# A change to a kernel

A Trainium2 kernel in raw Bass. Each change is traced through the code before it is run; then its result is given, and at the end why.

## The inputs

From the reference program:

~~~python
D_MODEL = 1024
BATCH = 1
SEQ = 1024
DEPTH = 2
QBLOCK = 128
WINDOW = 128
EPS = 1e-6
ROPE_THETA = 10000.0
MLA_HEADS = D_MODEL // 128
MLA_Q_RANK = D_MODEL // 4
MLA_KV_RANK = D_MODEL // 8
MLA_NOPE = 64
MLA_ROPE = 32
MLA_V = 64
SWA_HEADS = D_MODEL // 128
SWA_KV_HEADS = SWA_HEADS // 4
SWA_HEAD_DIM = 64
FOX_HEADS = D_MODEL // 64
FOX_HEAD_DIM = 64
FOX_WIDTH = FOX_HEADS * FOX_HEAD_DIM
FORGET_BIAS_INIT = 2.0
EVEN_WIDTH = MLA_HEADS * MLA_V + SWA_HEADS * SWA_HEAD_DIM
EVEN_SPLITS = (MLA_Q_RANK, MLA_KV_RANK, MLA_ROPE, SWA_HEADS * SWA_HEAD_DIM,
               SWA_KV_HEADS * SWA_HEAD_DIM, SWA_KV_HEADS * SWA_HEAD_DIM, EVEN_WIDTH)
ODD_SPLITS = (FOX_WIDTH, FOX_WIDTH, FOX_WIDTH, FOX_HEADS, FOX_WIDTH)
N_EVEN = (DEPTH + 1) // 2
N_ODD = DEPTH // 2
DEPTH_2 = 1
MIX_WIDTH = D_MODEL
MLSTM_WIDTH = D_MODEL // 2
MLSTM_HEADS = 4
MLSTM_HEAD_DIM = MLSTM_WIDTH // MLSTM_HEADS
CHUNK = 64
CONV_WIDTH = 4
POOL_WIDTH = MIX_WIDTH - MLSTM_WIDTH
MEM_LEN = 256
def setup_inputs(seed=0):
    out = dict(first_inputs(seed))
    for name, value in second_inputs(seed + 1).items():
        if name != "x":
            out[name + "_2"] = value
    return out
def setup_inputs(seed=0):
    import zlib
    import numpy as np
    out = dict(_drawn_inputs(seed))
    spreads = {}
    factors = {'e_g_in': 3.056,
     'e_g_q_a': 8.0,
     'e_g_kv_a': 8.0,
     'e_sinks': 36.514,
     'b_i_2': 64.0,
     'head_norm_g_2': 4.912,
     'router_bias_2': 2.912,
     'ln_moe_b_2': 2.853,
     'o_g_in': 8.0,
     'o_b_f': 5.364,
     'pool_scale_2': 3.677}
    for name, (base, spread) in spreads.items():
        noise = np.random.default_rng([zlib.crc32(name.encode()), seed]).standard_normal(out[name].shape)
        drawn = base * np.exp(spread * noise) if base else spread * noise
        out[name] = __import__('jax').numpy.asarray(drawn.astype(out[name].dtype))
    for name, factor in factors.items():
        out[name] = (out[name] * factor).astype(out[name].dtype)
    return out
~~~

## The kernel

This version passes the check below. Parts that the changes do not touch are left out, as marked.

~~~python
from contextlib import ExitStack
import concourse.bass as bass
from concourse import mybir
F32 = mybir.dt.float32
BF16 = mybir.dt.bfloat16
I32 = mybir.dt.int32
U32 = mybir.dt.uint32
ALU = mybir.AluOpType
ACT = mybir.ActivationFunctionType
AXX = mybir.AxisListType.X
MUL, ADD, SUB, MAX, MIN = ALU.mult, ALU.add, ALU.subtract, ALU.max, ALU.min
S = 1024
# ... lines 13 to 42 left out
KW = 256
class Event:
    def __init__(self, sem, base=0):
        self.sem, self.base, self.n = sem, base, 0
    def block(self, n):
        at = self.n
        self.n += n
        return at
    def again(self, n=0):
        at = self.block(n)
        return Event(self.sem, self.base + at)
# ... lines 54 to 60 left out
    def wait_ge(self, event, value):
        if value > self.seen.get(id(event), 0):
            self.eng.wait_ge(event.sem, event.base + value)
            self.seen[id(event)] = value
# ... lines 65 to 72 left out
def program(nc, x, positions, e_g_in, e_w_in, e_g_q_a, e_w_q_up, e_g_kv_a, e_w_kv_up, e_sinks, e_w_out,
# ... lines 74 to 78 left out
    with ctx:
# ... lines 80 to 83 left out
        PS = ctx.enter_context(nc.psum_tensor("banks", [128, 4096], F32))
# ... lines 85 to 103 left out
        HT = area(32 * KW).rearrange("p (k s) -> p k s", k=8)
# ... lines 105 to 107 left out
        XB = [area(4 * KW) for _ in range(3)]
# ... lines 109 to 115 left out
        def bank(b, n=1):
            return PS[:, 512 * b:512 * (b + n)]
        def cols(buf, t):
            return buf[:, :, 128 * t:128 * t + 128]
        def tiled(buf, k):
            return buf.rearrange("p (k c) -> p k c", k=k)
# ... lines 122 to 127 left out
        def mm(o, a, b, start, stop):
            return pe.matmul(o, a, b, start=start, stop=stop)
# ... lines 130 to 146 left out
        w_g2 = tiled(weights("gates of swa", 2, 1), 8)
# ... lines 148 to 163 left out
        P = Waits(pe)
# ... lines 165 to 294 left out
        def pe_entry():
            P.wait_ge(d_c, 16)
            for i in range(NT + 2):
# ... lines 298 to 304 left out
                if 1 <= i <= NT:
# ... lines 306 to 311 left out
                    for k in range(NK):
                        m = mm(bank(6 + t % 2)[:, 0:416], HT[:, k, 128 * t:128 * t + 128], wA[:, k, :], k == 0, k == 7)
# ... lines 314 to 327 left out
        def act_entry():
            act_entry_squares(0)
            act_entry_squares(1)
            for i in range(NT + 2):
# ... lines 332 to 339 left out
                if i < NT:
                    C.wait_ge(x_turned, 2 * i + 1)
                    act.activation(HT[:, 0:4, 128 * i:128 * i + 128], tiled(bank(4), 4), ACT.Copy).then_inc(ht_a.sem, 1)
# ... lines 343 to 352 left out
        def dve_entry():
# ... lines 354 to 358 left out
            for i in range(NT + 3):
# ... lines 360 to 369 left out
                if i < NT:
                    V.wait_ge(x_turned, 2 * i + 2)
                    vec.tensor_copy(HT[:, 4:8, 128 * i:128 * i + 128], tiled(bank(5), 4)).then_inc(ht_v.sem, 1)
# ... lines 373 to 482 left out
        at8 = [stats(8) for _ in range(6)]
# ... lines 484 to 585 left out
        def dve_pairs(st, largest, gate, gate_ready, filler):
            for s in range(st.n + 2):
                if s < st.n:
                    largest(s)
                if 1 <= s <= st.n:
                    i = s - 1
                    p, t, a8 = i // 8, i % 8, at8[i % 6]
                    V.wait_ge(ex_done, st.ex + 2 * i + 2)
                    vs(vec.reciprocal(a8[:, 4:6], a8[:, 2:4]))
# ... lines 595 to 598 left out
                    vec.tensor_tensor(tiled(st.GR[:, i % 4, :], 2), tiled(gate(p, t), 2),
                                      a8[:, 4:6].rearrange("p (h c) -> p h c", c=1).to_broadcast([128, 2, 64]),
# ... lines 601 to 617 left out
        def act_gate(src, u, free):
            C.wait_ge(gate_done, free)
            act.activation(GE[u % 2][:, 0:128], src, ACT.Tanh, scale=0.5).then_inc(f_a.sem, 1)
        def dve_gate(dst, src, u, f):
            V.wait_ge(f_a, f)
            vec.scalar_tensor_tensor(dst, GE[u % 2][:, 0:128], 1.0, src, ADD, MUL).then_inc(gate_done.sem, 1)
        GT = [tiled(XB[0], 8), tiled(XB[1], 8)]
# ... lines 625 to 637 left out
        def pe_mla_unit(q, u):
# ... lines 639 to 641 left out
            else:
                landed(P, "gates of mla")
                for k in range(NK):
                    m = mm(mla_bank(q, u)[:, 0:128], HT[:, k, 128 * n:128 * n + 128], w_g1[:, k, 128 * q:128 * q + 128],
# ... lines 646 to 663 left out
        def act_mla_unit(q, u):
# ... lines 665 to 672 left out
            else:
                act_gate(zb[:, 0:128], 8 * q + n, mla.g + 8 * q + n - 1)
        def act_mla_filler(s):
            if s < 24:
                for u in MLA_STEPS[s % 8]:
                    act_mla_unit(s // 8 + 1, u)
        def dve_mla_unit(q, u):
            kind, n = MLA_UNITS[u]
            if kind == "g":
                dve_gate(GT[q % 2][:, n, :], mla_bank(q, u)[:, 0:128], 8 * q + n, mla.fa + 10 * q + u + 1)
        def dve_mla_filler(s):
            if s < 24:
                for u in MLA_STEPS[s % 8]:
                    dve_mla_unit(s // 8 + 1, u)
        def pe_mla_scores(s):
            p, t = s // 8, s % 8
            n = 128 * (t + 1)
            P.wait_ge(f_a, mla.fa + 10 * p + 5)
            for h in range(2):
                P.wait_ge(ex_done, mla.ex + 2 * s - 1 + h)
                sc = bank(2 * h, 2)
                for b in range(0, n, 512):
                    w = min(512, n - b)
                    mm(sc[:, b:b + w], QT8[0:96, 2 * p + h, 128 * t:128 * t + 128], KA[2 * (p % 2) + h][0:96, b:b + w], True,
                       b + w != n)
                mm(sc[:, n - 128:n], identb[:, :], maskq[:, :], False, True).then_inc(s_done.sem, 1)
        def pe_mla():
            for u in range(4, 10):
                pe_mla_first(u)
            meet(P, queries_over)
            P.wait_ge(f_a, mla.fa + 9)
            P.wait_ge(gate_done, mla.g + 7)
            pe_pairs(mla, pe_mla_scores, lambda p, h, b: VM[:, b, 64 * (2 * p + h):64 * (2 * p + h) + 64], pe_mla_filler)
        def act_mla_exponentials(s):
            n, a8 = 128 * (s % 8 + 1), at8[s % 6]
            for h in range(2):
                C.wait_ge(mx_done, mla.mx + 2 * s + h + 1)
                if 2 * s + h >= 3:
                    i, h_ = divmod(2 * s + h - 3, 2)
                    mla.turned(C, ("p", i, h_, i % 8 // 4))
                act.activation(mla.weights(s, h)[:, 0:n], bank(2 * h, 2)[:, 0:n], ACT.Exp, bias=a8[:, h:h + 1],
                               accum_out=a8[:, 2 + h:3 + h]).then_inc(ex_done.sem, 1)
        def act_mla():
            meet(C, queries_over)
            for u in range(10):
                act_mla_unit(0, u)
            act_pairs(mla, act_mla_exponentials, act_mla_filler)
        def dve_mla_largest(s):
            n, a8 = 128 * (s % 8 + 1), at8[s % 6]
            for h in range(2):
                V.wait_ge(s_done, mla.s + 2 * s + h + 1)
                vec.tensor_reduce(a8[:, h:h + 1], bank(2 * h, 2)[:, 0:n], AXX, MAX, negate=True).then_inc(mx_done.sem, 1)
        def dve_mla():
            meet(V, queries_over)
            for u in range(10):
                dve_mla_unit(0, u)
            dve_pairs(mla, dve_mla_largest, lambda p, t: GT[p % 2][:, t, :], lambda p, t: mla.g + 8 * p + t + 1, dve_mla_filler)
        KS = [scr(0, 1024), scr(4, 1024)]
        VS = tiled(scr(8, 1024), 8)
        QS = [scr(12, 1024), scr(16, 1024)]
        SW = [scr(20 + 2 * i, 512) for i in range(4)]
        PW = [scr(28 + 2 * i, 512) for i in range(8)]
        GRS = [tiled(scr(44, 512), 4), tiled(XB[2][:, 512:1024], 4)]
        GRTS = scr(46, 512)
        DM = CST[:, C_DM:C_DM + 256]
        sw_added, sw_max, sw_exp = event("window_masked"), event("window_max"), event("window_exponentials")
        sw_turned, sw_out, sw_pv, sw_gated = event("window_turned"), event("window_turned_out"), event("window_values"), event("window_gated")
        ws_done, sw_gr = event("window_scores"), event("window_gates_by_sums")
        for e in (sw_added, sw_max, sw_exp, ws_done, sw_gr):
            e.block(32)
        for e in (sw_pv, sw_gated):
            e.block(8)
        sw_turned.block(40)
        sw_out.block(40)
        swa_f, swa_fa, swa_g = f_pe.block(50), f_a.block(50), gate_done.block(32)
        swa_over = over(sw_gated, sw_out, f_a, gate_done, sw_turned, sw_pv)
        SWA_FIRST = [("k", 0, 0), ("k", 0, 1)] + [("v", 0, t) for t in range(8)] + [("q", 0, 0), ("q", 0, 1)]
        SWA_STEPS = [[("g", s // 8, s % 8)] + ([("q", s // 8 + 1, s % 8 // 5)] if s < 24 and s % 8 in (2, 5) else []) for s in range(32)]
        SWA_UNITS = SWA_FIRST + [u for step in SWA_STEPS for u in step]
        def swa_gates(n):
# ... lines 753 to 759 stand in the diff
            if kind == "k":
                for k in range(NK):
                    m = mm(bank(b), w_skv[:, k, 0:128], HT[:, k, 512 * j:512 * j + 512], k == 0, k == 7)
            elif kind == "v":
                for k in range(NK):
                    m = mm(bank(b)[:, 0:128], HT[:, k, 128 * j:128 * j + 128], w_skv[:, k, 128:256], k == 0, k == 7)
            elif kind == "q":
                landed(P, "queries of swa")
                for k in range(NK):
                    m = mm(bank(b), w_sq[:, k, 128 * q:128 * q + 128], HT[:, k, 512 * j:512 * j + 512], k == 0, k == 7)
# ... lines 770 to 776 stand in the diff
            C.wait_ge(f_pe, swa_f + SWA_UNITS.index(unit) + 1)
            if kind == "k":
                for g in range(2):
                    for h in range(2):
                        m = act.activation(KS[g][64 * h:64 * h + 64, 512 * j:512 * j + 512],
                                           bank(b)[64 * g:64 * g + 64, :], ACT.Copy)
                m.then_inc(f_a.sem, 1)
            elif kind == "v":
                act.activation(VS[:, j, :], bank(b)[:, 0:128], ACT.Copy, scale=0.5).then_inc(f_a.sem, 1)
            elif kind == "q":
# ... lines 787 to 798 stand in the diff
                swa_turn["p", s - 1] = len(swa_turn)
            if s >= 6 and s % 4 == 2:
                swa_turn["o", s // 4 - 1] = len(swa_turn)
        def swa_steps(s):
            return SWA_STEPS[s] if s < 32 else []
        def pe_swa():
            meet(P, mla_over)
            landed(P, "keys of swa")
            for n, unit in enumerate(SWA_FIRST):
                pe_swa_unit(unit, 6 + n % 2, n - 1)
            for s in range(32 + 3):
                if s < 32:
                    p, t = s // 8, s % 8
                    lo = 128 if t == 0 else 0
                    k0 = 128 * t - 128 + lo
                    sc = bank(2 * (s % 2), 2)
                    P.wait_ge(sw_added, s - 1)
                    P.wait_ge(f_a, swa_fa + swa_queries(p))
                    for h in range(2):
                        m = mm(sc[:, 512 * h + lo:512 * h + 256], QS[p % 2][64 * h:64 * h + 64, 128 * t:128 * t + 128],
                               KS[p // 2][64 * h:64 * h + 64, k0:k0 + 256 - lo], True, True)
                    m.then_inc(ws_done.sem, 1)
                if s >= 5 and s % 4 == 1:
                    g = s // 4 - 1
                    p = g // 2
                    P.wait_ge(sw_out, swa_turn["p", s - 2] + 1)
                    P.wait_ge(sw_gated, g)
                    for i in range(4 * g, 4 * g + 4):
                        t = i % 8
                        blocks = [1] if t == 0 else [0, 1]
                        for c in blocks:
                            for h in range(2):
                                m = mm(bank(6)[64 * h:64 * h + 64, 128 * (i % 4):128 * (i % 4) + 128],
                                       VS[:, t - 1 + c, 64 * (p // 2):64 * (p // 2) + 64],
# ... lines 833 to 839 stand in the diff
                    tb, sw3 = bank(4 + k % 2), tiled(SW[i % 4], 2)
                    P.wait_ge(sw_exp, i + 1)
                    P.wait_ge(sw_out, k - 1)
                    for h in range(2):
                        for c in ([1] if i % 8 == 0 else [0, 1]):
                            m = tr(tb[:, 256 * h + 128 * c:256 * h + 128 * c + 128], sw3[:, h, 128 * c:128 * c + 128])
                    m.then_inc(sw_turned.sem, 1)
                for unit in swa_steps(s)[1:]:
                    pe_swa_unit(unit, 7, SWA_UNITS.index(unit))
                if s >= 6 and s % 4 == 2:
                    g = s // 4 - 1
                    k = swa_turn["o", g]
                    P.wait_ge(sw_gr, 4 * g + 4)
                    P.wait_ge(sw_out, k - 1)
                    for m_ in range(4):
                        m = tr(bank(4 + k % 2)[:, 128 * m_:128 * m_ + 128], GRS[g % 2][:, m_, :])
                    m.then_inc(sw_turned.sem, 1)
        def act_swa():
            meet(C, mla_over)
            for n, unit in enumerate(SWA_FIRST):
                act_swa_unit(unit, 6 + n % 2)
            for s in range(32 + 3):
                if s < 32:
                    lo = 128 if s % 8 == 0 else 0
                    sw3, a8 = tiled(SW[s % 4], 2), at8[s % 6]
                    C.wait_ge(sw_max, s + 1)
                    for h in range(2):
                        act.activation(sw3[:, h, lo:256], sw3[:, h, lo:256], ACT.Exp, bias=a8[:, h:h + 1],
                                       accum_out=a8[:, 4 + h:5 + h])
                    act.activation(a8[:, 2:4], a8[:, 2:4], ACT.Exp).then_inc(sw_exp.sem, 1)
                for unit in swa_steps(s)[:1]:
                    act_swa_unit(unit, 7)
                if 1 <= s <= 32:
                    i = s - 1
                    lo = 128 if i % 8 == 0 else 0
                    k = swa_turn["p", i]
                    C.wait_ge(sw_turned, k + 1)
                    C.wait_ge(sw_pv, i // 4 - 1)
                    act.activation(tiled(PW[i % 8], 2)[:, :, lo:256], tiled(bank(4 + k % 2), 2)[:, :, lo:256],
                                   ACT.Copy).then_inc(sw_out.sem, 1)
                for unit in swa_steps(s)[1:]:
                    act_swa_unit(unit, 7)
                if s >= 6 and s % 4 == 2:
                    g = s // 4 - 1
                    k = swa_turn["o", g]
                    C.wait_ge(sw_turned, k + 1)
                    C.wait_ge(sw_gated, g)
                    act.activation(GRTS, bank(4 + k % 2), ACT.Copy).then_inc(sw_out.sem, 1)
        def dve_swa():
            meet(V, mla_over)
            for s in range(32 + 4):
                if s < 32:
                    p, t = s // 8, s % 8
                    lo = 128 if t == 0 else 0
                    sc, sw3, a8 = bank(2 * (s % 2), 2), tiled(SW[s % 4], 2), at8[s % 6]
                    V.wait_ge(ws_done, s + 1)
                    if s >= 4:
                        V.wait_ge(sw_turned, swa_turn["p", s - 4] + 1)
                    for h in range(2):
                        m = vec.scalar_tensor_tensor(sw3[:, h, lo:256], DM[:, lo:256], -2.0 ** -(2 * p + h + 1),
                                                     sc[:, 512 * h + lo:512 * h + 256], MUL, ADD)
                    m.then_inc(sw_added.sem, 1)
                    V.wait_ge(sw_added, s + 1)
                    vs(vec.tensor_reduce(a8[:, 0:2], sw3[:, :, lo:256], AXX, MAX))
                    vs.done()
                    vs(vec.tensor_tensor(a8[:, 0:2], a8[:, 0:2], snk[:, 2 * p:2 * p + 2], MAX))
                    vs.done()
                    vs(vec.tensor_tensor(a8[:, 2:4], snk[:, 2 * p:2 * p + 2], a8[:, 0:2], SUB))
                    vec.tensor_scalar(a8[:, 0:2], a8[:, 0:2], -1.0, None, MUL).then_inc(sw_max.sem, 1)
                if 1 <= s <= 32:
                    a8 = at8[(s - 1) % 6]
                    V.wait_ge(sw_exp, s)
                    vs(vec.tensor_tensor(a8[:, 4:6], a8[:, 4:6], a8[:, 2:4], ADD))
                    vs.done()
                    vs(vec.reciprocal(a8[:, 6:8], a8[:, 4:6]))
                if 2 <= s <= 33:
                    i = s - 2
                    p, t, a8 = i // 8, i % 8, at8[i % 6]
                    V.wait_ge(gate_done, swa_g + i + 1)
                    if i >= 8:
                        V.wait_ge(sw_turned, swa_turn["o", i // 4 - 2] + 1)
                    vs.done()
                    vec.tensor_tensor(tiled(GRS[i // 4 % 2][:, i % 4, :], 2), tiled(GT[p % 2][:, t, :], 2),
                                      a8[:, 6:8].rearrange("p (h c) -> p h c", c=1).to_broadcast([128, 2, 64]),
                                      MUL).then_inc(sw_gr.sem, 1)
                if s >= 7 and s % 4 == 3:
                    g = s // 4 - 1
                    V.wait_ge(sw_pv, g + 1)
                    V.wait_ge(sw_out, swa_turn["o", g] + 1)
                    vec.tensor_tensor(OT[:, 4 + g // 2, 512 * (g % 2):512 * (g % 2) + 512], bank(6), GRTS,
                                      MUL).then_inc(sw_gated.sem, 1)
                for unit in swa_steps(s):
                    dve_swa_unit(unit, 7)
        def sp_window():
            wi = e_w_in[0]
            Y.wait_ge(f_pe, swa_f)
            load_k(w_skv, wi[:, 928:1184], d_w[1])
            load_k(w_g2, wi[:, 1696:2208], d_w[2])
            Y.wait_ge(pv_done, mla.pv + 8)
            load_k(w_sq, wi[:, 416:928], d_w[0])
            load_k(w_o1[0], e_w_out[0][:, 0:512], d_w[3])
            Y.wait_ge(f_pe, swa_f + swa_queries(3))
            load_k(w_o1[1], e_w_out[0][:, 512:1024], d_w[0])
        class Step:
            def __init__(self, sq):
                self.eps, self.pow, self.xn = eps_done.block(NT), pow_done.block(NT), xn_done.block(NT)
                self.sq = sq_done.block(NT) if sq else None
                self.turn, self.a, self.v = x_turned.block(2 * NT), ht_a.block(NT), ht_v.block(NT)
                self.proj, self.res = proj_done.block(NT), res_done.block(NT)
        def load_tile(src, t, st):
            d = d_x[t % 3]
            load(XB[t % 3], src[128 * t:128 * t + 128, :], d)
        def x_landed(eng, base, t):
            eng.wait_ge(d_x[t % 3], base[t % 3] + 16 * (t // 3 + 1))
        def x_block():
            return [d.block(16 * n) for d, n in zip(d_x, (3, 3, 2))]
        x_entry = x_block()
        def pe_out(st, w, names, before, more=None, ahead=None):
            meet(P, before)
            for n in names:
                landed(P, n)
            for i in range(NT + 2):
                if i < NT:
                    sb = bank(2 * (i % 2), 2)
                    P.wait_ge(res_done, st.res + i - 1)
                    for n in range(2):
                        for k in range(NK):
                            m = mm(sb[:, 512 * n:512 * n + 512], OT[:, k, 128 * i:128 * i + 128], w[n][:, k, :], k == 0, k == 7)
                    m.then_inc(proj_done.sem, 1)
                elif i == NT and ahead is not None:
                    ahead()
                if 1 <= i <= NT:
                    P.wait_ge(xn_done, st.xn + i)
                    P.wait_ge(ht_a, st.a + i - 1)
                    P.wait_ge(ht_v, st.v + i - 1)
                    turn_tile(XN[(i - 1) % 2], x_turned)
                if i >= 2 and more is not None:
                    P.wait_ge(ht_a, st.a + i - 1)
                    P.wait_ge(ht_v, st.v + i - 1)
                    more(i - 2)
        def act_turned(st, t):
            C.wait_ge(x_turned, st.turn + 2 * t + 1)
            act.activation(HT[:, 0:4, 128 * t:128 * t + 128], tiled(bank(4), 4), ACT.Copy).then_inc(ht_a.sem, 1)
        def dve_turned(st, t):
            V.wait_ge(x_turned, st.turn + 2 * t + 2)
            vec.tensor_copy(HT[:, 4:8, 128 * t:128 * t + 128], tiled(bank(5), 4)).then_inc(ht_v.sem, 1)
        def act_out_rms(st, before, stored):
            meet(C, before)
            for i in range(NT + 1):
                if i < NT:
                    C.wait_ge(res_done, st.res + i + 1)
                    C.wait_ge(x_turned, st.turn + 2 * i - 2)
                    if stored is not None and i >= 2:
                        C.wait_ge(d_sn[i % 2], stored[i % 2] + 16 * (i // 2))
                    act.activation(XN[i % 2], XB[i % 3], ACT.Square, scale=1.0 / 32.0,
                                   accum_out=ent[i % 3][:, 0:1]).then_inc(sq_done.sem, 1)
                if i >= 1:
                    act_turned(st, i - 1)
        def dve_out_rms(st, before, xb, gains):
            meet(V, before)
            for i in range(NT + 1):
                if i < NT:
                    s, buf = ent[i % 3], XB[i % 3]
                    V.wait_ge(proj_done, st.proj + i + 1)
                    x_landed(V, xb, i)
                    vec.tensor_tensor(buf, buf, bank(2 * (i % 2), 2), ADD).then_inc(res_done.sem, 1)
                if i >= 1:
                    dve_turned(st, i - 1)
                if i < NT:
                    V.wait_ge(sq_done, st.sq + i + 1)
                    vec.tensor_scalar(s[:, 1:2], s[:, 0:1], EPS, None, ADD).then_inc(eps_done.sem, 1)
                    V.wait_ge(d_g, gains)
                    V.wait_ge(pow_done, st.pow + i + 1)
                    vec.scalar_tensor_tensor(XN[i % 2], buf, s[:, 2:3], GN_O, MUL, MUL).then_inc(xn_done.sem, 1)
        def pool_rms(st):
            for i in range(NT):
# ... lines 1016 to 1058 left out
        def load_fox(p):
            wo_ = o_w_in[0]
            for j, at in enumerate((0, 1024, 2048, 3088)):
                load_k(fw[p][:, :, 128 * j:128 * j + 128], wo_[:, at + 128 * p:at + 128 * p + 128], d_w[(1, 3)[p % 2]])
# ... lines 1063 to 1090 left out
        def pe_forget(n):
            for k in range(NK):
                m = mm(bank(6 + n)[0:16, :], WF[:, k, 0:16], HT[:, k, 512 * n:512 * n + 512], k == 0, k == 7)
# ... lines 1094 to 1099 left out
        def pe_fox_unit(q, j):
            landed(P, f"fox {q}")
            zb = fox_bank(q, j)
            if j < 4:
                w, n = j // 2, j % 2
                for k in range(NK):
                    m = mm(zb, fw[q][:, k, 128 * w:128 * w + 128], HT[:, k, 512 * n:512 * n + 512], k == 0, k == 7)
            else:
                for half in range(2):
                    t = 2 * (j - 4) + half
                    for k in range(NK):
                        m = mm(zb[:, 256 * half:256 * half + 256], HT[:, k, 128 * t:128 * t + 128], fw[q][:, k, 256:512],
# ... lines 1112 to 1165 left out
        def act_fox_exponentials(s):
            n, a8 = 128 * (s % 8 + 1), at8[s % 6]
            for h in range(2):
                C.wait_ge(mx_done, fox.mx + 2 * s + h + 1)
                w = fox.weights(s, h)[:, 0:n]
                act.activation(w, w, ACT.Exp, bias=a8[:, h:h + 1], scale=-1.0, accum_out=a8[:, 2 + h:3 + h]).then_inc(ex_done.sem, 1)
# ... lines 1172 to 1182 left out
        def dve_fox_largest(s):
            p, n, a8 = s // 8, 128 * (s % 8 + 1), at8[s % 6]
            V.wait_ge(d_aug[p % 2], 32 * (p // 2 + 1))
            for h in range(2):
# ... lines 1187 to 1189 left out
                vec.tensor_tensor_reduce(fox.weights(s, h)[:, 0:n], NB[p % 2][:, h, 0:n], bank(2 * h, 2)[:, 0:n], 1.0, BIG,
                                         ADD, MIN, a8[:, h:h + 1]).then_inc(mx_done.sem, 1)
# ... lines 1192 to 1232 left out
        class Units:
# ... lines 1234 to 1241 left out
            def bank(self, key):
                return bank(6 + self.of[key][0] % 2)
            def free(self, key):
# ... lines 1245 to 1313 left out
        def load_mix(h):
            for j in range(4):
                at = 512 * j + 128 * h
                load_k(mw[h][:, :, 128 * j:128 * j + 128], w_in_2[0][:, at:at + 128], d_w[turns[h]])
# ... lines 1318 to 1345 left out
        def pe_mix_qk(h, w, n):
            landed(P, f"mix {h}")
            zb = mix.free(("qk"[w], h, n))
            for k in range(NK):
                m = mm(zb, mw[h][:, k, 128 * w:128 * w + 128], HT[:, k, 512 * n:512 * n + 512], k == 0, k == 7)
            m.then_inc(f_pe.sem, 1)
        def pe_mix_vo(h, t):
            zb = mix.free(("vo", h, t))
            for k in range(NK):
                m = mm(zb[:, 0:256], HT[:, k, 128 * t:128 * t + 128], mw[h][:, k, 256:512], k == 0, k == 7)
            m.then_inc(f_pe.sem, 1)
        def pe_mix_wb(h):
            P.wait_ge(gate_step, 7)
            for n in range(2):
                mm(mix.free(("wb", h, n)), SEL[0:4, 128 * h:128 * h + 128], T1[0:4, 512 * n:512 * n + 512], True,
# ... lines 1361 to 1452 left out
        def pe_mix_gates(n):
            gb = mix.free(("ig", n))
            for k in range(NK):
                m = mm(gb[0:36, :], WF[:, k, :], HT[:, k, 512 * n:512 * n + 512], k == 0, k == 7)
# ... lines 1457 to 1462 left out
        def pe_mix_gates_2():
# ... lines 1464 to 1469 left out
            mm(mix.free("so")[:, 0:32], ones_r[:, 0:128], SO4[0:4, :], True, True).then_inc(f_pe.sem, 1)
# ... lines 1471 to 1704 left out
        def pe_pools(s):
            for piece in POOLS.get(s, ()):
                g = piece[1]
                if piece[0] == "u":
                    n = piece[2]
                    landed(P, "pools")
                    ub = mix.free(piece)
                    for k in range(NK):
                        m = mm(ub, w_pin[:, k, 128 * g:128 * g + 128], HT[:, k, 512 * n:512 * n + 512], k == 0, k == 7)
                    m.then_inc(f_pe.sem, 1)
                else:
                    landed(P, "pool mix")
                    P.wait_ge(pool_in, 4 - g)
                    for n in range(2):
                        mm(mix.free(("pm", g, n)), w_pmix[:, g, :], UM[g % 2][:, 512 * n:512 * n + 512], True,
# ... lines 1720 to 1767 left out
        def dve_out_ln(st, before, xb, gains, stored, per=16):
# ... lines 1769 to 1791 left out
        def act_out_ln(st, before, ahead=None):
# ... lines 1793 to 1864 left out
        def pe_cross_keys(j, c):
            landed(P, f"memory {j}")
            kb = xu.free(("k", j, c))
# ... lines 1868 to 1880 left out
        def pe_cross():
# ... lines 1882 to 1886 left out
            for j in range(2):
                landed(P, f"memory {2 + j}")
                for t in range(2):
                    vb = xu.free(("v", j, t))
# ... lines 1891 to 1893 left out
            for j in range(2):
                landed(P, f"cross {j}")
                for c in range(4):
                    for n in range(2):
                        qb = xu.free(("q", j, c, n))
                        for k in range(NK):
                            m = mm(qb, wq[j][:, k, 128 * c:128 * c + 128], HT[:, k, 512 * n:512 * n + 512], k == 0, k == 7)
# ... lines 1901 to 1903 left out
            for s in range(NT + 3):
                if s < NT:
                    P.wait_ge(xe_done, s - 1)
                    sc = bank(2 * (s % 2), 2)
                    for h in range(4):
                        for k in range(2):
                            m = mm(sc[:, 256 * h:256 * h + 256], OT[:, 2 * h + k, 128 * s:128 * s + 128], KX[:, 2 * h + k, :],
# ... lines 1911 to 1946 left out
        def act_cross():
# ... lines 1948 to 1958 left out
            for s in range(NT + 3):
# ... lines 1960 to 1964 left out
                if s < NT:
                    C.wait_ge(xm_done, s + 1)
                    C.wait_ge(px_turned, 2 * s - 2)
                    sc, e = bank(2 * (s % 2), 2), ent8[s % 3]
                    for h in range(4):
                        m = act.activation(PX[s % 2][:, 256 * h:256 * h + 256], sc[:, 256 * h:256 * h + 256], ACT.Exp,
# ... lines 1971 to 2051 left out
        def pe_route(t):
            P.wait_ge(d_r, 48)
            for k in range(NK):
                m = mm(bank(6)[:, 16 * t:16 * t + 16], HT[:, k, 128 * t:128 * t + 128], RW[:, k, :], k == 0, k == 7)
# ... lines 2056 to 2432 left out
        def pe_all():
            for e in range(16):
                wb, wd = tiled(WR[e % 2], 8), tiled(WD[e % 2], 2)
                P.wait_ge(fb_w[e % 2], 48 * (e // 2 + 1))
                for t in range(NT):
# ... lines 2438 to 2442 left out
                    for k in range(NK):
                        m = mm(bank(6 + i % 2), HT[:, k, 128 * t:128 * t + 128], wb[:, k, :], k == 0, k == 7)
# ... lines 2445 to 2655 left out
~~~

## The check

Each version is built for the chip and then run in the instruction-level simulator with its race detector on. The run must end, and the outputs must be finite and agree with the reference within bounds. A version can fail by a data race, a semaphore race, a deadlock, NaN or inf, wrong values, a read of memory that it has not written, or a refusal by the build. The simulator fills memory that was never written with NaN and refuses most reads of bytes that still belong to an earlier tile. The race detector takes semaphore waits and drains, with what follows from them, as order. Queue order serves between TensorE's matmuls and transposes, except in the row-tile case below; on another engine it does not order a compute instruction's write after an earlier compute instruction's read, whatever the distance. It also counts as data races, when nothing orders them, two engines on one PSUM bank and 32-partition quadrant, reads included; two matmuls from different row tiles of one tiling mode into one bank and quadrant; and two Pool instructions in which different Q7 cores both read or both write the same 16 partitions, the cores being counted from each operand's start partition. A wait on an engine's compute instruction covers its earlier compute instructions. Most reads of SBUF or PSUM bytes last written under another tensor's name are refused, padding included.

## Change 1, to the kernel above

~~~diff
--- before.py
+++ after.py
@@ -753,7 +753,10 @@
             return len([u for u in SWA_UNITS[:max(n, 0)] if u[0] == "g"])
         def swa_queries(p):
             return SWA_UNITS.index(("q", p, 1)) + 1
-        def pe_swa_unit(unit, b, free):
+        def swa_part(n):
+            two = SWA_UNITS[n][0] == "g" and SWA_UNITS[n - 1][0] == "g"
+            return 128 * (swa_gates(n) % 2), n - 1 if two else n
+        def pe_swa_unit(unit, b, free, at=0):
             P.wait_ge(f_a, swa_fa + free)
             P.wait_ge(gate_done, swa_g + swa_gates(free))
             kind, q, j = unit
@@ -770,7 +773,8 @@
             else:
                 landed(P, "gates of swa")
                 for k in range(NK):
-                    m = mm(bank(b)[:, 0:128], HT[:, k, 128 * j:128 * j + 128], w_g2[:, k, 128 * q:128 * q + 128], k == 0, k == 7)
+                    m = mm(bank(b)[:, at:at + 128], HT[:, k, 128 * j:128 * j + 128], w_g2[:, k, 128 * q:128 * q + 128],
+                           k == 0, k == 7)
             m.then_inc(f_pe.sem, 1)
         def act_swa_unit(unit, b):
             kind, q, j = unit
@@ -787,12 +791,14 @@
                 C.wait_ge(ws_done, 8 * (q - 1))
                 act.activation(QS[q % 2][:, 512 * j:512 * j + 512], bank(b), ACT.Copy, scale=0.125).then_inc(f_a.sem, 1)
             else:
-                act_gate(bank(b)[:, 0:128], 8 * q + j, swa_g + 8 * q + j - 1)
+                at = swa_part(SWA_UNITS.index(unit))[0]
+                act_gate(bank(b)[:, at:at + 128], 8 * q + j, swa_g + 8 * q + j - 1)
         def dve_swa_unit(unit, b):
             kind, q, j = unit
             if kind == "g":
                 V.wait_ge(sw_gr, 8 * (q - 1))
-                dve_gate(GT[q % 2][:, j, :], bank(b)[:, 0:128], 8 * q + j, swa_fa + SWA_UNITS.index(unit) + 1)
+                at = swa_part(SWA_UNITS.index(unit))[0]
+                dve_gate(GT[q % 2][:, j, :], bank(b)[:, at:at + 128], 8 * q + j, swa_fa + SWA_UNITS.index(unit) + 1)
         swa_turn = {}
         for s in range(32 + 3):
             if 1 <= s <= 32:
@@ -833,7 +839,8 @@
                                        PW[i % 8][:, 256 * h + 128 * c:256 * h + 128 * c + 128], c == blocks[0], c == 1)
                     m.then_inc(sw_pv.sem, 1)
                 for unit in swa_steps(s)[:1]:
-                    pe_swa_unit(unit, 7, SWA_UNITS.index(unit))
+                    at, free = swa_part(SWA_UNITS.index(unit))
+                    pe_swa_unit(unit, 7, free, at)
                 if 1 <= s <= 32:
                     i = s - 1
                     k = swa_turn["p", i]
~~~

### Trace

1. Hunks in order.
 - Hunk 1 adds `swa_part(n)`, which returns a column offset `128 * (swa_gates(n) % 2)` and a free count of `n - 1` when units n and n-1 are both gates, else n. `pe_swa_unit` gains `at=0`.
 - Hunk 2 makes the gate matmul write `bank(b)[:, at:at + 128]`.
 - Hunk 3 makes `act_gate` and `dve_gate` read the same columns.
 - Hunk 4 makes the first unit of each PE step (always a gate) pass `free, at` from `swa_part`, on bank 7. The waits involved are `P.wait_ge(f_a, swa_fa + free)` and `P.wait_ge(gate_done, swa_g + swa_gates(free))`.

2. Unit indices. `SWA_FIRST` has 2 + 8 + 2 = 12 units, indices 0 to 11. Step 0 gives g(0,0) = 12, step 1 gives g(0,1) = 13, step 2 gives g(0,2) = 14 and q(1,0) = 15, step 3 gives 16, step 4 gives 17, step 5 gives 18 and q(1,1) = 19. In total there are 12 + 32 + 6 = 50 units, which agrees with `f_pe.block(50)`.

3. Offsets. `swa_gates(n)` counts gates before n: n=12 gives 0, n=13 gives 1, n=14 gives 2, n=16 gives 3. So `at` is 0, 128, 0, 128. All three engines derive `at` from the same unit index, so writer and readers name the same columns. Columns 0:256 lie within one 512-column bank, and 128 fp32 outputs per matmul are legal.

4. Free counts. n=12: unit 11 is a q, so free = 12. n=13: both gates, so free = 12 and the gate wait is `swa_gates(12)` = 0. n=14: free = 13, gate wait 1. n=16: unit 15 is a q, so free = 16, gate wait 3. n=17: free = 16, gate wait 3. The last, g(3,7) = 49: unit 48 is g(3,6), so free = 48 and gate wait 30.

5. Are values at risk from sharing a bank between two halves? The gate group at n=13 begins with `k == 0` as start. The Trainium skill's PSUM page says that a first matmul clears the written bits over the whole 2 KiB bank but leaves the data. Group 12 has run all its eight matmuls before group 13 begins on the in-order TensorE, so nothing still accumulates in columns 0:128. The finished data stays for its readers. For the same half, n=14 rewrites columns 0:128 and waits for f_a 13 and gate_done 1, which cover both reads of unit 12. That closes value corruption by rewriting within the code's own terms.

6. Does a q unit overwrite a gate that is still in use? `for unit in swa_steps(s)[1:]` keeps `SWA_UNITS.index(unit)`. For q(1,0), index 15, the waits are f_a 15 and gate_done `swa_gates(15)` = 3, so all three gates are read. The following gate, n=16, waits for f_a 16, the q evacuation. Both directions are closed.

7. Is the bank still shared between engines with nothing ordering them? At s=1 PE writes bank 7, columns 128:256, all 128 partitions. The reads of unit 12 are ACT's `act_gate(bank(b)[:, at:at + 128], ...)`, a Tanh from bank 7 columns 0:128, and DVE's `scalar_tensor_tensor(dst, GE[u % 2][:, 0:128], 1.0, src, ...)`, whose `src` is the same PSUM. The columns are disjoint, but bank and quadrants are the same. The PSUM page of the Trainium skill says that a TensorE write with a ScalarE or VectorE read on one bank and quadrant collides even at disjoint columns, so ordering has to go by bank.

8. Other PE waits before unit 13, taken from the code. After gate 12 in step 0: `if 1 <= s <= 32` is false, `swa_steps(0)[1:]` is empty, and no "o" turn happens. In step 1: `P.wait_ge(sw_added, s - 1)` is sw_added 0, which is vacuous. `P.wait_ge(f_a, swa_fa + swa_queries(0))` is index 11 + 1 = 12, only the evacuations of `SWA_FIRST`. The branch `s >= 5` is false. `landed(P, "gates of swa")` concerns a weight load. The gate's own waits are f_a 12 and gate_done 0 in the block. ACT's Tanh for unit 12 is the 13th f_a increment, and DVE's read is the first gate_done increment. Neither is required.

9. Is the reverse order supplied? ACT waits `f_pe >= swa_f + 13` for unit 12, which PE's gate 12 satisfies; it does not need gate 13. DVE waits f_a 13. So neither read waits for the end of the unit 13 matmuls. Nothing orders the pair in either direction.

10. Does timing hide it? ACT reaches the Tanh of unit 12 only after `C.wait_ge(sw_max, 1)`, the whole DVE chain for step 0, plus three activations. PE needs only two score matmuls between gate 12 and gate 13. The reads therefore can fall on or after the eight gate matmuls, and the order is left to chance.

11. A middle trip, s=4, n=17. PE waited for sw_exp 3 in step 3 and for sw_added 3 in step 4, which cover ACT exponentials and DVE additions through step 2. ACT reads unit 16 after its step-3 exponentials, and DVE reads it at the end of its step 3. The gate's free count of 16 and gate wait of 3 leave both reads out. The same gap is open here, and at s=31, where PE has sw_exp 30, sw_added 30, f_a 48 and gate_done 30 against readers of unit 48.

12. Remaining suspicions. `GE[u % 2]` is still protected by `C.wait_ge(gate_done, free)` in `act_gate`. No wait was raised, so no new cycle can form. The increment counts of f_pe, f_a and gate_done are unchanged, with one engine incrementing each. Operands keep their memories, and DVE has one PSUM input.

13. Weighing. Deadlock, semaphore race, wrong values and illegal operands all closed. The open item is the bank conflict on bank 7: the PE write of gate n against the ACT and DVE reads of gate n-1, first at s=1. It is unordered on every schedule. The forecast is a data race by PSUM bank conflict.

Verdict before the run: it fails with a data race (chance of passing: 4 in 100).

### Result

The version failed with a data race.

~~~text
PsumBankConflict: PSUM bank conflict (core 0): Activation READ(banks) and the earlier PE WRITE(banks) both use PSUM bank 7, partitions 0-31, and nothing orders them: the earlier instruction is PE instruction #1220 and engine Activation is only synchronized with PE instructions through #1210.
Prior Instruction I-2008 :  PE Matmult out=[dt.float32@banks_set+3712:[[4096, 128], [1, 128]]] in=[dt.float32@arena_set+28160:[[52920, 128], [1, 128]], dt.float32@arena_set+7296:[[52920, 128], [1, 128]]] start_tensor_calc=False stop_tensor_calc=True tile_size=(128, 128) tile_position=(0, 0)  update:S[filler_projected]++1
Current Instruction I-9393 : ACT Activation wait:S[filler_projected]>=53 out=[dt.float32@arena_set+34816:[[52920, 128], [1, 128]]] in=[dt.float32@banks_set+3584:[[4096, 128], [1, 128]], 0, 0.5, 0] func=ActivationFunctionType.Tanh  update:S[filler_out]++1
~~~

## Why change 1 failed

Another version passed the same check. Against the failing version:

~~~diff
--- before.py
+++ after.py
@@ -753,10 +753,9 @@
             return len([u for u in SWA_UNITS[:max(n, 0)] if u[0] == "g"])
         def swa_queries(p):
             return SWA_UNITS.index(("q", p, 1)) + 1
-        def swa_part(n):
-            two = SWA_UNITS[n][0] == "g" and SWA_UNITS[n - 1][0] == "g"
-            return 128 * (swa_gates(n) % 2), n - 1 if two else n
-        def pe_swa_unit(unit, b, free, at=0):
+        def swa_bank(unit):
+            return (7, 2, 3)[SWA_UNITS.index(unit) % 3]
+        def pe_swa_unit(unit, b, free):
             P.wait_ge(f_a, swa_fa + free)
             P.wait_ge(gate_done, swa_g + swa_gates(free))
             kind, q, j = unit
@@ -773,8 +772,7 @@
             else:
                 landed(P, "gates of swa")
                 for k in range(NK):
-                    m = mm(bank(b)[:, at:at + 128], HT[:, k, 128 * j:128 * j + 128], w_g2[:, k, 128 * q:128 * q + 128],
-                           k == 0, k == 7)
+                    m = mm(bank(b)[:, 0:128], HT[:, k, 128 * j:128 * j + 128], w_g2[:, k, 128 * q:128 * q + 128], k == 0, k == 7)
             m.then_inc(f_pe.sem, 1)
         def act_swa_unit(unit, b):
             kind, q, j = unit
@@ -791,14 +789,12 @@
                 C.wait_ge(ws_done, 8 * (q - 1))
                 act.activation(QS[q % 2][:, 512 * j:512 * j + 512], bank(b), ACT.Copy, scale=0.125).then_inc(f_a.sem, 1)
             else:
-                at = swa_part(SWA_UNITS.index(unit))[0]
-                act_gate(bank(b)[:, at:at + 128], 8 * q + j, swa_g + 8 * q + j - 1)
+                act_gate(bank(b)[:, 0:128], 8 * q + j, swa_g + 8 * q + j - 1)
         def dve_swa_unit(unit, b):
             kind, q, j = unit
             if kind == "g":
                 V.wait_ge(sw_gr, 8 * (q - 1))
-                at = swa_part(SWA_UNITS.index(unit))[0]
-                dve_gate(GT[q % 2][:, j, :], bank(b)[:, at:at + 128], 8 * q + j, swa_fa + SWA_UNITS.index(unit) + 1)
+                dve_gate(GT[q % 2][:, j, :], bank(b)[:, 0:128], 8 * q + j, swa_fa + SWA_UNITS.index(unit) + 1)
         swa_turn = {}
         for s in range(32 + 3):
             if 1 <= s <= 32:
@@ -817,8 +813,8 @@
                     p, t = s // 8, s % 8
                     lo = 128 if t == 0 else 0
                     k0 = 128 * t - 128 + lo
-                    sc = bank(2 * (s % 2), 2)
-                    P.wait_ge(sw_added, s - 1)
+                    sc = bank(0, 2)
+                    P.wait_ge(sw_added, s)
                     P.wait_ge(f_a, swa_fa + swa_queries(p))
                     for h in range(2):
                         m = mm(sc[:, 512 * h + lo:512 * h + 256], QS[p % 2][64 * h:64 * h + 64, 128 * t:128 * t + 128],
@@ -839,8 +835,7 @@
                                        PW[i % 8][:, 256 * h + 128 * c:256 * h + 128 * c + 128], c == blocks[0], c == 1)
                     m.then_inc(sw_pv.sem, 1)
                 for unit in swa_steps(s)[:1]:
-                    at, free = swa_part(SWA_UNITS.index(unit))
-                    pe_swa_unit(unit, 7, free, at)
+                    pe_swa_unit(unit, swa_bank(unit), SWA_UNITS.index(unit) - 2)
                 if 1 <= s <= 32:
                     i = s - 1
                     k = swa_turn["p", i]
@@ -852,7 +847,7 @@
                             m = tr(tb[:, 256 * h + 128 * c:256 * h + 128 * c + 128], sw3[:, h, 128 * c:128 * c + 128])
                     m.then_inc(sw_turned.sem, 1)
                 for unit in swa_steps(s)[1:]:
-                    pe_swa_unit(unit, 7, SWA_UNITS.index(unit))
+                    pe_swa_unit(unit, swa_bank(unit), SWA_UNITS.index(unit) - 2)
                 if s >= 6 and s % 4 == 2:
                     g = s // 4 - 1
                     k = swa_turn["o", g]
@@ -875,7 +870,7 @@
                                        accum_out=a8[:, 4 + h:5 + h])
                     act.activation(a8[:, 2:4], a8[:, 2:4], ACT.Exp).then_inc(sw_exp.sem, 1)
                 for unit in swa_steps(s)[:1]:
-                    act_swa_unit(unit, 7)
+                    act_swa_unit(unit, swa_bank(unit))
                 if 1 <= s <= 32:
                     i = s - 1
                     lo = 128 if i % 8 == 0 else 0
@@ -885,7 +880,7 @@
                     act.activation(tiled(PW[i % 8], 2)[:, :, lo:256], tiled(bank(4 + k % 2), 2)[:, :, lo:256],
                                    ACT.Copy).then_inc(sw_out.sem, 1)
                 for unit in swa_steps(s)[1:]:
-                    act_swa_unit(unit, 7)
+                    act_swa_unit(unit, swa_bank(unit))
                 if s >= 6 and s % 4 == 2:
                     g = s // 4 - 1
                     k = swa_turn["o", g]
@@ -898,7 +893,7 @@
                 if s < 32:
                     p, t = s // 8, s % 8
                     lo = 128 if t == 0 else 0
-                    sc, sw3, a8 = bank(2 * (s % 2), 2), tiled(SW[s % 4], 2), at8[s % 6]
+                    sc, sw3, a8 = bank(0, 2), tiled(SW[s % 4], 2), at8[s % 6]
                     V.wait_ge(ws_done, s + 1)
                     if s >= 4:
                         V.wait_ge(sw_turned, swa_turn["p", s - 4] + 1)
@@ -936,7 +931,7 @@
                     vec.tensor_tensor(OT[:, 4 + g // 2, 512 * (g % 2):512 * (g % 2) + 512], bank(6), GRTS,
                                       MUL).then_inc(sw_gated.sem, 1)
                 for unit in swa_steps(s):
-                    dve_swa_unit(unit, 7)
+                    dve_swa_unit(unit, swa_bank(unit))
         def sp_window():
             wi = e_w_in[0]
             Y.wait_ge(f_pe, swa_f)
~~~

`swa_part` gives two consecutive gates alternate halves of bank 7 and lowers the second's `free` to `n - 1`. Gate 13 therefore waits for `f_a` 12 and `gate_done` 0, values that leave out both reads of gate 12.

The message fits exactly. `S[filler_projected]>=53` is `swa_f + 13` with `swa_f` 40, so the Tanh reads gate 12 at offset 3584. The matmul at 3712 = 3584 + 128, with `stop_tensor_calc=True`, is the last of gate 13. The Tanh is ordered only through PE #1210; two score matmuls and eight gate matmuls later comes #1220.

The deciding rule is that PSUM conflicts count per bank and 32-partition quadrant, not per column. It comes from the PSUM page, and the message applies it.

The repair cures it. `swa_bank` rotates units over banks 7, 2 and 3, and `SWA_UNITS.index(unit) - 2` waits for the unit three earlier, which from unit 15 on is the last user of that bank. Gate 12 follows unit 11 in bank 7; the `swa_queries(0)` = 12 wait before the scores covers it. Banks 2 and 3 come free because the scores use `bank(0, 2)` with `P.wait_ge(sw_added, s)`.

A chip would be harmed whenever the accesses overlap: the PSUM page measured `PSUM_COLLISION` and mostly wrong read data, even at disjoint columns. Overlap in this kernel is not run.

The trace in hindsight. The forecast was right, by the real cause. Step 7 decided it with the bank rule, and steps 8 and 9 showed that neither side waits for the other. 

Recounted: indices 12 to 49, `f_a` 12 and `gate_done` 0 for gate 13, then `f_a` 16 and `gate_done` 3 for gate 17, and `f_a` 48 and `gate_done` 30 for gate 49 all hold.

The message confirms the ACT half at the first trip. The DVE read of gate 12 and the later trips of step 11 stay not run, though the same arithmetic applies. The passing version has neither, since adjacent gates use different banks.

To carry over. When a change splits a PSUM bank into column halves and relaxes the wait to match, check that every PE write still waits for all ScalarE and VectorE reads of that bank and quadrant, because disjoint columns give no protection.
